# A change to a kernel

A Trainium2 kernel in Tile. Each change is traced through the code before it is run; then its result is given, and at the end why.

## The inputs

From the reference program:

~~~python
D_MODEL = 2048
BATCH = 1
SEQ = 256
DEPTH = 1
D_CONV = D_MODEL // 2
CONV_WIDTH = 3
N_HEADS = 16
N_KV_HEADS = 4
HEAD_DIM = 64
D_ATTN = N_HEADS * HEAD_DIM
D_KV = N_KV_HEADS * HEAD_DIM
WINDOW = 128
BLOCK = 128
ROPE_THETA = 10000.0
N_BRANCH = 2
D_FF = 5632
EPS = 1e-6
SPLIT_SIZES = (D_CONV, D_CONV, D_CONV, D_ATTN, D_KV, D_KV, D_MODEL, D_MODEL)
SPLIT_POINTS = tuple(int(p) for p in np.cumsum(SPLIT_SIZES)[:-1])
D_IN_PROJ = int(sum(SPLIT_SIZES))
kernel_name = "hybrid_gated_shortconv_swa_convffn"
_drawn_inputs = setup_inputs
def setup_inputs(seed: int = 0) -> dict:
    key = jax.random.key(seed)
    ks = jax.random.split(key, 16)
    f32 = jnp.float32
    def nrm(k, shape, fan_in):
        return jax.random.normal(k, shape, f32) * (fan_in ** -0.5)
    x = jax.random.normal(ks[0], (BATCH, SEQ, D_MODEL), f32)
    return {
        "x": x,
        "norm_mix_g": 1.0 + 0.02 * jax.random.normal(ks[1], (DEPTH, D_MODEL), f32),
        "w_in": nrm(ks[2], (DEPTH, D_MODEL, D_IN_PROJ), D_MODEL),
        "b_gate": 0.02 * jax.random.normal(ks[3], (DEPTH, N_BRANCH * D_MODEL), f32),
        "conv_a_w": nrm(ks[4], (DEPTH, CONV_WIDTH, D_CONV), CONV_WIDTH),
        "w_out_a": nrm(ks[5], (DEPTH, D_CONV, D_MODEL), D_CONV),
        "sink_logits": 0.5 * jax.random.normal(ks[6], (DEPTH, N_HEADS), f32),
        "w_o_attn": nrm(ks[7], (DEPTH, D_ATTN, D_MODEL), D_ATTN),
        "w_mix_out": nrm(ks[8], (DEPTH, D_MODEL, D_MODEL), D_MODEL),
        "norm_ffn_g": 1.0 + 0.02 * jax.random.normal(ks[9], (DEPTH, D_MODEL), f32),
        "ffn_w_up": nrm(ks[10], (DEPTH, D_MODEL, 2 * D_FF), D_MODEL),
        "ffn_conv_w": nrm(ks[11], (DEPTH, CONV_WIDTH, 2 * D_FF), CONV_WIDTH),
        "ffn_conv_b": 0.02 * jax.random.normal(ks[12], (DEPTH, 2 * D_FF), f32),
        "ffn_w_down": nrm(ks[13], (DEPTH, D_FF, D_MODEL), D_FF),
        "norm_final_g": 1.0 + 0.02 * jax.random.normal(ks[14], (D_MODEL,), f32),
    }
def setup_inputs(seed=0):
    import zlib
    import numpy as np
    out = dict(_drawn_inputs(seed))
    spreads = {}
    factors = {'norm_mix_g': 2.88,
     'b_gate': 8.0,
     'sink_logits': 64.0,
     'norm_ffn_g': 12.908,
     'ffn_conv_b': 13.439,
     'norm_final_g': 7.759}
    for name, (base, spread) in spreads.items():
        noise = np.random.default_rng([zlib.crc32(name.encode()), seed]).standard_normal(out[name].shape)
        drawn = base * np.exp(spread * noise) if base else spread * noise
        out[name] = __import__('jax').numpy.asarray(drawn.astype(out[name].dtype))
    for name, factor in factors.items():
        out[name] = (out[name] * factor).astype(out[name].dtype)
    return out
~~~

## The kernel

This version passes the check below.

~~~python
from contextlib import ExitStack
import concourse.bass as bass
import concourse.tile as tile
from concourse import mybir
from concourse._compat import with_exitstack
F32 = mybir.dt.float32
F32R = mybir.dt.float32r
AF = mybir.ActivationFunctionType
ALU = mybir.AluOpType
AX = mybir.AxisListType
PSUM = bass.MemoryType.PSUM
P = 128
D = 2048
T = 256
KT = D // P
D_CONV = 1024
HEADS = 16
HD = 64
D_FF = 5632
FT = D_FF // P
EPS = 1e-6
WINDOW = 128
THETA = 10000.0
CH = 8
V_GMIX = 0
V_GFFN = V_GMIX + KT
V_GFIN = V_GFFN + KT
V_BGATE = V_GFIN + KT
V_CONVA = V_BGATE + 2 * KT
V_FCW = V_CONVA + 3 * 8
V_FCB = V_FCW + 3 * 2 * FT
V_SINK = V_FCB + 2 * FT
V_END = V_SINK + HEADS
C_COS = 0
C_SIN = C_COS + T
C_MASK = C_SIN + T
C_ID = C_MASK + T
C_END = C_ID + P
PAIRS = [(t, 4 + t) for t in range(4)] + [(8 + t, 12 + t) for t in range(4)]
@with_exitstack
def hybrid_block_kernel(ctx: ExitStack, tc: tile.TileContext, xT, w_in, w_oa, w_o, w_mix, w_up, w_dn, vec, cst, out):
    nc = tc.nc
    ctx.enter_context(tc.manual_schedule())
    cpool = ctx.enter_context(tc.tile_pool(name="cpool", bufs=1))
    wpool = ctx.enter_context(tc.tile_pool(name="wpool", bufs=4))
    spool = ctx.enter_context(tc.tile_pool(name="spool", bufs=2))
    lin = ctx.enter_context(tc.tile_pool(name="lin", bufs=4, space=PSUM))
    aps = ctx.enter_context(tc.tile_pool(name="aps", bufs=1, space=PSUM))
    x = cpool.tile([P, KT, T], F32, tag="x", name="x")
    vt = cpool.tile([P, V_END], F32, tag="vt", name="vt")
    ct = cpool.tile([P, C_END], F32, tag="ct", name="ct")
    ones = cpool.tile([P, P], F32, tag="ones", name="ones")
    eps = cpool.tile([P, 1], F32, tag="eps", name="eps")
    nsink = cpool.tile([P, HEADS], F32, tag="nsink", name="nsink")
    ident = ct[:, C_ID : C_ID + P]
    def col(i):
        return vt[:, i : i + 1]
    def by_half(a):
        return a.rearrange("p (s h t) -> p h s t", s=2, h=2)
    box = {}
    def lazy(key, make):
        if key not in box:
            box[key] = make()
        return box[key]
    due, active = [], []
    now, count = [0], [0]
    def at(n, fn):
        due.append((n, count[0], fn))
        count[0] += 1
    def later(n, fn):
        at(now[0] + n, fn)
    def begin(fn, *args):
        g = fn(*args)
        if hasattr(g, "send") and next(g, 0) != 0:
            active.append(g)
    def step():
        for g in list(active):
            if next(g, 0) == 0:
                active.remove(g)
    def finish():
        while active:
            step()
    def run_due():
        step()
        while True:
            ready = sorted(d for d in due if d[0] <= now[0])
            if not ready:
                return
            due.remove(ready[0])
            begin(ready[0][2])
    FETCH, HI, LO = 6, 3, 2
    def run(groups):
        chunks = []
        for size, jobs, pre in groups:
            n = jobs[0][1]
            for k0 in range(0, n, size):
                for i, job in enumerate(jobs):
                    first = pre and (lambda stage, k0, kn, pre=pre, i=i: pre(stage, k0, kn, i))
                    chunks.append((job, k0, min(size, n - k0), first))
        raws, his, los, banks = {}, {}, {}, {}
        def fetch(c):
            (w, *_), k0, kn, pre = chunks[c]
            if pre is not None:
                pre(0, k0, kn)
            raws[c] = wpool.tile([P, CH, P], F32, tag="raw", name="raw", bufs=5)
            nc.sync.dma_start(raws[c][:, :kn, :], w[:, k0 : k0 + kn, :])
        def high(c):
            (_, _, _, _, *halves), k0, kn, pre = chunks[c]
            if pre is not None:
                pre(1, k0, kn)
            if halves:
                his[c] = lazy("last", lambda: cpool.tile([P, FT, P], F32R, tag="B", name="last"))[:, k0 : k0 + kn, :]
            else:
                his[c] = wpool.tile([P, CH, P], F32R, tag="whi", name="whi")
            nc.scalar.copy(his[c][:, :kn, :], raws[c][:, :kn, :])
        def low(c):
            _, k0, kn, pre = chunks[c]
            if pre is not None:
                pre(2, k0, kn)
            los[c] = wpool.tile([P, CH, P], F32R, tag="wlo", name="wlo", bufs=3)
            nc.vector.tensor_tensor(los[c][:, :kn, :], raws.pop(c)[:, :kn, :], his[c][:, :kn, :], op=ALU.subtract)
        nxt = 0
        for c, (job, k0, kn, _) in enumerate(chunks):
            while nxt <= c + FETCH:
                for fn, i in ((fetch, nxt), (high, nxt - FETCH + HI), (low, nxt - FETCH + LO)):
                    if 0 <= i < len(chunks):
                        fn(i)
                nxt += 1
            _, n, rhs, epi, *halves = job
            if k0 == 0:
                banks[id(job)] = lin.tile([P, 2 * T], F32, tag="ps", name="ps")
            ps = banks[id(job)]
            hi, lo = his.pop(c), los.pop(c)
            for k in range(k0, k0 + kn):
                a, i, last = rhs(k), k - k0, k == n - 1
                if not last and not (halves and k):
                    nc.tensor.matmul(ps, hi[:, i, :], a, start=k == 0, stop=False)
                nc.tensor.matmul(ps[:, 0:T], lo[:, i, :], a[:, 0:T], start=False, stop=False)
                if halves and k:
                    nc.tensor.matmul(by_half(ps)[:, 0], hi[:, i, :], by_half(a)[:, 0], start=False, stop=last)
                elif last:
                    nc.tensor.matmul(ps, hi[:, i, :], a, start=False, stop=True)
            now[0] += 1
            run_due()
            if k0 + kn == n:
                begin(epi, banks.pop(id(job)))
        finish()
    def split(dst, src):
        nc.scalar.copy(dst[:, 0:T], src)
        yield 1
        nc.vector.tensor_tensor(dst[:, T : 2 * T], src, dst[:, 0:T], op=ALU.subtract)
    def gsplit_hi(dst, src, g):
        nc.scalar.mul(dst[:, 0:T], src, g)
    def gsplit_lo(dst, src, g):
        nc.vector.scalar_tensor_tensor(dst[:, T : 2 * T], src, g, dst[:, 0:T], op0=ALU.mult, op1=ALU.subtract)
    def total(ps, dst=None):
        b = spool.tile([P, T], F32, tag="evb", name="evb")
        nc.scalar.copy(b, ps[:, T : 2 * T])
        yield 1
        if dst is None:
            dst = spool.tile([P, T], F32, tag="evt", name="evt")
        nc.vector.tensor_tensor(dst, ps[:, 0:T], b, op=ALU.add)
        return dst
    rr = {}
    def inv_rms(parts, r, tag="tp"):
        n = r.shape[-1]
        acc = aps.tile([P, 2 * T], F32, tag=tag, name="nps")[:, 0:n]
        for i, a in enumerate(parts):
            nc.tensor.matmul(acc, ones, a, start=i == 0, stop=i == len(parts) - 1)
        yield 1
        ln = spool.tile([P, T], F32, tag="evb", name="ln")[:, 0:n]
        nc.scalar.activation(ln, acc, AF.Ln, bias=eps)
        v = spool.tile([P, T], F32, tag="evt", name="nv")[:, 0:n]
        nc.vector.tensor_scalar(v, acc, EPS, None, op0=ALU.add)
        r0 = spool.tile([P, T], F32, tag="sq", name="r0")[:, 0:n]
        nc.scalar.activation(r0, ln, AF.Exp, scale=-0.5)
        yield 1
        t = spool.tile([P, T], F32, tag="evs", name="nt")[:, 0:n]
        nc.vector.tensor_tensor(t, r0, r0, op=ALU.mult)
        nc.vector.scalar_tensor_tensor(t, t, -0.5, v, op0=ALU.mult, op1=ALU.mult)
        nc.vector.scalar_tensor_tensor(r, t, 1.5, r0, op0=ALU.add, op1=ALU.mult)
    def new_r(name):
        rr["r"] = cpool.tile([P, T], F32, tag="r", name=name)
        return rr["r"]
    def conv3(dst, src, w0, w1, w2, bias):
        if bias is None:
            nc.scalar.mul(dst, src, w1)
        else:
            nc.scalar.activation(dst, src, AF.Identity, bias=bias, scale=w1)
        yield 1
        nc.vector.scalar_tensor_tensor(dst[:, 1:T], src[:, 0 : T - 1], w0, dst[:, 1:T], op0=ALU.mult, op1=ALU.add)
        nc.vector.scalar_tensor_tensor(
            dst[:, 0 : T - 1], src[:, 1:T], w2, dst[:, 0 : T - 1], op0=ALU.mult, op1=ALU.add
        )
    def sumsq(k, src, acc):
        sq = spool.tile([P, T], F32, tag="sq", name="sq") if k else acc
        nc.gpsimd.tensor_tensor(sq, src, src, op=ALU.mult)
        if k:
            nc.gpsimd.tensor_tensor(acc, acc, sq, op=ALU.add)
    nc.scalar.dma_start(vt[:, 0:V_BGATE], vec[:, 0:V_BGATE])
    nc.vector.memset(ones, 1.0 / D)
    nc.vector.memset(eps, EPS)
    nc.scalar.preload_act_table_set("natural_log_exp_and_others")
    xs = cpool.tile([P, KT, 2 * T], F32R, tag="A", name="xs")
    warm = aps.tile([P, 2 * T], F32, tag="av", name="warm")
    for _ in range(13):
        nc.tensor.matmul(warm[:, 0:P], ones, ones, start=True, stop=True)
    sq1 = cpool.tile([P, KT, T], F32, tag="B", name="sq1")
    def load_x(a, b):
        nc.sync.dma_start(x[:, a:b, :], xT[:, a:b, :])
    def pre_x(stage, k0, kn, i):
        if stage == 0:
            if k0 == 0:
                if i < 2:
                    load_x(2 * i, 2 * i + 2)
            if i == 2 and k0 < 12:
                load_x(k0 + kn, k0 + 2 * kn)
            if k0 == 12 and i == 3:
                nc.sync.dma_start(ct, cst)
                nc.sync.dma_start(vt[:, V_BGATE:], vec[:, V_BGATE:])
            return
        if i < 2:
            for k in range(k0 + 2 * i, k0 + 2 * i + 2):
                if stage == 1 and k % 2 == 0:
                    gsplit_hi(xs[:, k, :], x[:, k, :], col(V_GMIX + k))
                elif stage == 2:
                    if k % 2:
                        nc.vector.tensor_scalar(xs[:, k, 0:T], x[:, k, :], col(V_GMIX + k), None, op0=ALU.mult)
                    gsplit_lo(xs[:, k, :], x[:, k, :], col(V_GMIX + k))
        if i == 1 and stage == 1:
            nc.scalar.square(sq1[:, k0 : k0 + kn, :], x[:, k0 : k0 + kn, :])
            if 0 < k0 < 12:
                nc.gpsimd.tensor_tensor(sq1[:, 0:4, :], sq1[:, 0:4, :], sq1[:, k0 : k0 + kn, :], op=ALU.add)
    cs = {}
    def r1():
        nc.vector.tensor_tensor(sq1[:, 0:4, :], sq1[:, 0:4, :], sq1[:, 12:16, :], op=ALU.add)
        nc.vector.tensor_tensor(sq1[:, 0:2, :], sq1[:, 0:2, :], sq1[:, 2:4, :], op=ALU.add)
        yield 1
        yield 1
        yield from inv_rms([sq1[:, 0, :], sq1[:, 1, :]], new_r("r1"))
        for name, c in (("cos", C_COS), ("sin", C_SIN)):
            cs[name] = ct[:, c : c + T]
            nc.vector.tensor_tensor(cs[name], cs[name], rr["r"], op=ALU.mult)
        nc.vector.tensor_scalar(nsink, vt[:, V_SINK : V_SINK + HEADS], -1.0, None, op0=ALU.mult)
    p0 = ctx.enter_context(ExitStack())
    def scaled(ps, dst=None):
        t = yield from total(ps)
        if dst is None:
            dst = spool.tile([P, T], F32, tag="evs", name="evs")
        nc.vector.tensor_tensor(dst, t, rr["r"], op=ALU.mult)
        return dst
    p1 = p0.enter_context(tc.tile_pool(name="p1", bufs=1))
    qs = p1.tile([P, 4, 2, 2, T], F32R, tag="qs", name="qs")
    kh = p1.tile([P, 2, 2, T], F32R, tag="kh", name="kh")
    kl = p1.tile([P, 2, 2, T], F32R, tag="kl", name="kl")
    vtok = p1.tile([P, 2, T], F32, tag="vtok", name="vtok")
    def rope(raw):
        yield 1
        rot = p1.tile([P, 2, T], F32, tag="rot", name="rot")
        rcos = p1.tile([P, 2, T], F32, tag="rcos", name="rcos")
        for s, d in ((32, 0), (0, 32), (96, 64), (64, 96)):
            nc.sync.dma_start(rot[d : d + 32], raw[s : s + 32])
        for i in range(2):
            nc.vector.tensor_tensor(rcos[:, i, :], raw[:, i, :], cs["cos"], op=ALU.mult)
        yield 1
        yield 1
        two = p1.tile([P, 2, 2, T], F32, tag="two", name="two")
        for i in range(2):
            nc.vector.tensor_tensor(rot[:, i, :], rot[:, i, :], cs["sin"], op=ALU.mult)
        for e in range(2):
            h = slice(64 * e, 64 * e + 64)
            nc.vector.tensor_tensor(two[h, e], rcos[h], rot[h], op=ALU.add)
        yield 1
        for e in range(2):
            nc.sync.dma_start(two[64 - 64 * e : 128 - 64 * e, e], two[64 * e : 64 * e + 64, e])
        yield 1
        yield 1
        return two
    def rope_k(raw):
        two = yield from rope(raw)
        nc.scalar.copy(kh, two)
        yield 1
        nc.vector.tensor_tensor(kl, two, kh, op=ALU.subtract)
    def rope_q(raw, t):
        two = yield from rope(raw)
        q = qs[:, t // 2]
        nc.scalar.copy(q, two)
        yield 1
        for e in range(2):
            h = slice(64 - 64 * e, 128 - 64 * e)
            nc.vector.tensor_tensor(q[h, e], two[h, e], q[h, e], op=ALU.subtract)
    def epi_qk(i, ps):
        if i % 2 == 0:
            box["qk"] = p1.tile([P, 2, T], F32, tag="qkraw", name="qkraw", bufs=2)
        raw = box["qk"]
        yield from total(ps, raw[:, i % 2, :])
        if i == 1:
            yield 1
            yield from rope_k(raw)
        elif i % 2 == 1:
            yield from rope_q(raw, i - 3)
    def epi_v(i, ps):
        v = p1.tile([P, T], F32, tag="vraw", name="vraw", bufs=2)
        yield from scaled(ps, v)
        yield 1
        yield 1
        tp = aps.tile([P, 2, T], F32, tag="tp", name="vtp")
        for b in range(2):
            nc.tensor.transpose(tp[:, b, 0:P], v[:, b * P : (b + 1) * P], ident)
        yield 1
        nc.scalar.copy(vtok[:, :, i * P : (i + 1) * P], tp[:, :, 0:P])
    probs = {}
    mask = ct[:, C_MASK : C_MASK + T]
    def att_scores(t, e):
        kv = t // 4
        sc = aps.tile([P, 2, T], F32, tag=f"s{e}", name=f"s{e}")
        for n in range(2):
            q = qs[:, t // 2, e, t % 2, n * P : (n + 1) * P]
            nc.tensor.matmul(sc[:, n, :], q, kh[:, e, kv, :], start=True, stop=False)
            nc.tensor.matmul(sc[:, n, :], q, kl[:, e, kv, :], start=False, stop=True)
        h = PAIRS[t][e]
        sink, ns = col(V_SINK + h), nsink[:, h : h + 1]
        flat = sc.rearrange("p n t -> p (n t)")
        nc.vector.tensor_tensor(flat[:, P : 3 * P], flat[:, P : 3 * P], mask, op=ALU.add)
        st = p1.tile([P, 8], F32, tag="st", name="st", bufs=4)
        mx, nm, den, es = (st[:, 2 * i : 2 * i + 2] for i in range(4))
        nc.vector.tensor_reduce(mx, sc, axis=AX.X, op=ALU.max, negate=True)
        nc.vector.tensor_scalar(nm, mx, HD**-0.5, ns, op0=ALU.mult, op1=ALU.min)
        yield 1
        p = p1.tile([P, 2, T], F32, tag="p", name="p", bufs=3)
        for n in range(2):
            nc.scalar.activation(
                p[:, n, :], sc[:, n, :], AF.Exp, bias=nm[:, n : n + 1], scale=HD**-0.5, accum_out=den[:, n : n + 1]
            )
        nc.scalar.activation(es, nm, AF.Exp, bias=sink)
        yield 1
        nc.vector.tensor_tensor(den, den, es, op=ALU.add)
        nc.vector.reciprocal(den, den)
        for n in range(2):
            nc.vector.tensor_scalar(p[:, n, :], p[:, n, :], den[:, n : n + 1], None, op0=ALU.mult)
        probs[t, e] = p
    def att_turn(t, e):
        p = probs.pop((t, e))
        tp = aps.tile([P, 2, T], F32, tag="tp", name="ptp")
        for b in range(2):
            for n in range(2):
                nc.tensor.transpose(tp[:, b, n * P : (n + 1) * P], p[:, n, b * P : (b + 1) * P], ident)
        yield 1
        pT = p1.tile([P, 2, T], F32, tag="pT", name="pT", bufs=2)
        nc.scalar.copy(pT, tp)
        probs[t, e] = pT
    def att_out(t):
        kv = t // 4
        o = aps.tile([P, 2 * T], F32, tag="av", name="av")
        pT = [probs.pop((t, e)) for e in range(2)]
        for b in range(2):
            for e in range(2):
                v0 = 128 * kv + 64 * e
                nc.tensor.matmul(
                    o[64 * e : 64 * e + 64, 0:T], vtok[:, b, v0 : v0 + HD], pT[e][:, b, :], start=b == 0, stop=b == 1
                )
        yield 1
        yield from split(box["B"][:, 8 + t, :], o[:, 0:T])
    conv = {}
    def epi_conv(j, what, ps):
        z = p1.tile([P, T], F32, tag="cvz", name=f"cv{what}", bufs=4)
        conv[what] = z
        yield from scaled(ps, z)
        if what == "v":
            u = conv["c"]
            nc.vector.tensor_tensor(u, u, z, op=ALU.mult)
            yield 1
            y = p1.tile([P, T], F32, tag="cvz", name="cvy", bufs=4)
            conv["y"] = y
            yield from conv3(y, u, col(V_CONVA + j), col(V_CONVA + 8 + j), col(V_CONVA + 16 + j), None)
        elif what == "b":
            y = conv["y"]
            nc.vector.tensor_tensor(y, y, z, op=ALU.mult)
            yield 1
            yield from split(box["B"][:, j, :], y)
    xr = lambda k: xs[:, k, :]
    def start_b():
        box["B"] = cpool.tile([P, 16, 2 * T], F32R, tag="B", name="ya_att")
    first = []
    for i in range(2):
        first.append((w_in[i], KT, xr, lambda ps, i=i: epi_qk(i, ps)))
    for i in range(2):
        first.append((w_in[2 + i], KT, xr, lambda ps, i=i: epi_v(i, ps)))
    at(12, r1)
    groups = [(4, first, pre_x)]
    def single(w, n, rhs, epi, size=CH):
        return (size, [(w, n, rhs, epi)], None)
    for i in range(8):
        groups.append(single(w_in[4 + i], KT, xr, lambda ps, i=i: epi_qk(2 + i, ps)))
    for j in range(8):
        for w, what in enumerate("cvb"):
            groups.append(single(w_in[12 + 3 * j + w], KT, xr, lambda ps, j=j, what=what: epi_conv(j, what, ps)))
    at(16, start_b)
    for t in range(8):
        for n, fn in (
            (0, lambda t=t: att_scores(t, 0)),
            (3, lambda t=t: att_scores(t, 1)),
            (5, lambda t=t: att_turn(t, 0)),
            (8, lambda t=t: att_turn(t, 1)),
            (10, lambda t=t: att_out(t)),
        ):
            at(29 + 22 * t // 4 + n, fn)
    def start_gates():
        p0.close()
        p1b = p0.enter_context(tc.tile_pool(name="p1b", bufs=1))
        return p1b.tile([P, 2 * KT, T], F32, tag="gates", name="gates")
    def epi_gate(i, ps):
        z = yield from scaled(ps)
        yield 1
        gates = lazy("gates", start_gates)
        nc.scalar.activation(gates[:, i, :], z, AF.Sigmoid, bias=col(V_BGATE + i))
    def epi_ya(m, ps):
        t = yield from total(ps)
        gates = box["gates"]
        nc.vector.tensor_tensor(gates[:, m, :], gates[:, m, :], t, op=ALU.mult)
    merged = lambda: lazy("m", lambda: cpool.tile([P, KT, 2 * T], F32R, tag="A", name="ms"))
    hsplit = lambda: lazy("h", lambda: cpool.tile([P, KT, 2 * T], F32R, tag="B", name="hs"))
    def epi_yb(m, ps):
        gates = box["gates"]
        t = yield from total(ps)
        nc.vector.tensor_tensor(t, t, gates[:, KT + m, :], op=ALU.mult)
        nc.vector.tensor_tensor(t, t, gates[:, m, :], op=ALU.add)
        yield 1
        yield from split(merged()[:, m, :], t)
    acc2 = spool.tile([P, T], F32, tag="acc", name="acc2", bufs=1)
    def epi_mix(m, ps):
        yield 1
        for i in range(2):
            nc.vector.tensor_tensor(x[:, m, :], x[:, m, :], ps[:, i * T : i * T + T], op=ALU.add)
        yield 1
        gsplit_hi(hsplit()[:, m, :], x[:, m, :], col(V_GFFN + m))
        sumsq(m, x[:, m, :], acc2)
        if m == KT - 1:
            later(3, r2)
        yield 1
        gsplit_lo(hsplit()[:, m, :], x[:, m, :], col(V_GFFN + m))
    for i in range(2 * KT):
        groups.append(single(w_in[36 + i], KT, xr, lambda ps, i=i: epi_gate(i, ps)))
    for m in range(KT):
        groups.append(single(w_oa[m], 8, lambda k: box["B"][:, k, :], lambda ps, m=m: epi_ya(m, ps)))
        groups.append(single(w_o[m], 8, lambda k: box["B"][:, 8 + k, :], lambda ps, m=m: epi_yb(m, ps)))
    def outer_first(jobs, n):
        groups.append((4, jobs[:n], None))
        groups.extend((CH, [job], None) for job in jobs[n:])
    outer_first([(w_mix[m], KT, lambda k: merged()[:, k, :], lambda ps, m=m: epi_mix(m, ps)) for m in range(KT)], 3)
    def start_ffn():
        p0.close()
        box["p2"] = p0.enter_context(tc.tile_pool(name="p2", bufs=1))
        actA = cpool.tile([P, KT, 2 * T], F32R, tag="A", name="actA")
        actC = box["p2"].tile([P, FT - KT, 2 * T], F32R, tag="actC", name="actC")
        return actA, actC
    def act(k):
        actA, actC = box["act"]
        return actA[:, k, :] if k < KT else actC[:, k - KT, :]
    half = {}
    def r2():
        yield from inv_rms([acc2], new_r("r2"))
    def epi_up(i, which, ps):
        c = i + which * FT
        t = yield from scaled(ps)
        yield 1
        lazy("act", start_ffn)
        p2 = box["p2"]
        y = p2.tile([P, T], F32, tag=f"up{which}", name=f"up{which}", bufs=2)
        yield from conv3(y, t, col(V_FCW + c), col(V_FCW + 2 * FT + c), col(V_FCW + 4 * FT + c), col(V_FCB + c))
        if which == 0:
            yield 1
            s = p2.tile([P, T], F32, tag="sg", name="sg", bufs=2)
            half[i] = s
            nc.scalar.activation(s, y, AF.Sigmoid)
            yield 1
            nc.vector.tensor_tensor(s, s, y, op=ALU.mult)
        else:
            s = half.pop(i)
            nc.vector.tensor_tensor(s, s, y, op=ALU.mult)
            yield 1
            yield from split(act(i), s)
    def epi_dn(m, ps):
        yield 1
        if m == 0:
            box["acc3"] = spool.tile([P, T], F32, tag="acc", name="acc3", bufs=1)
            nc.scalar.preload_act_table_set("natural_log_exp_and_others")
        h = x[:, m, :]
        for i in range(2):
            nc.vector.tensor_tensor(h, h, ps[:, i * T : i * T + T], op=ALU.add)
        sumsq(m, h, box["acc3"])
        nc.scalar.mul(h, h, col(V_GFIN + m))
    def finale(ps):
        m, H = KT - 1, T // 2
        r, acc, hi = new_r("r3"), box["acc3"], box["last"]
        more = lin.tile([P, 2 * T], F32, tag="ps", name="more")[:, 0:T]
        def second(a, b):
            for k in range(a, b):
                nc.tensor.matmul(more, hi[:, k, :], by_half(act(k))[:, 1], start=k == 1, stop=k == FT - 1)
        def add(h, part):
            nc.vector.tensor_tensor(h, h, part, op=ALU.add)
        for half in range(2):
            cols = slice(half * H, half * H + H)
            h = x[:, m, cols]
            if half == 0:
                add(h, by_half(ps)[:, 0, 0])
                add(h, by_half(ps)[:, 0, 1])
                second(1, 16)
            else:
                add(h, more[:, 0:H])
                add(h, more[:, H : 2 * H])
            sq = spool.tile([P, T], F32, tag="sq", name="sq")[:, 0:H]
            nc.scalar.square(sq, h)
            for i, _ in enumerate(inv_rms([acc[:, cols], sq], r[:, cols], tag=("tp", "av")[half])):
                if half == 0 and i == 0:
                    second(16, FT)
                    add(x[:, m, H:T], by_half(ps)[:, 1, 0])
                    add(x[:, m, H:T], by_half(ps)[:, 1, 1])
            nc.scalar.mul(h, h, col(V_GFIN + m))
            for i, (a, b) in enumerate(((0, 1), (1, 4), (4, 8), (8, 12), (12, 16))):
                eng = nc.gpsimd if half == 0 and a == 8 else nc.vector
                y = x[:, a:b, cols]
                eng.tensor_tensor(y, y, r[:, cols].unsqueeze(1).to_broadcast([P, b - a, H]), op=ALU.mult)
                (nc.scalar if half and i % 2 else nc.sync).dma_start(out[half, :, a:b, :], y)
    jobs = []
    for i in range(FT):
        for which in range(2):
            epi = lambda ps, i=i, which=which: epi_up(i, which, ps)
            jobs.append((w_up[2 * i + which], KT, lambda k: hsplit()[:, k, :], epi))
    outer_first(jobs, 3)
    jobs = [(w_dn[m], FT, act, lambda ps, m=m: epi_dn(m, ps)) for m in range(KT - 1)]
    outer_first(jobs + [(w_dn[KT - 1], FT, act, finale, True)], 2)
    run(groups)
    assert not due, due
def _constants():
    import numpy as np
    half = HD // 2
    inv = np.float32(THETA) ** (-np.arange(half, dtype=np.float32) / np.float32(half))
    ang = (np.arange(T, dtype=np.float32)[:, None] * inv[None, :]).astype(np.float32).astype(np.float64)
    p = np.arange(P)
    c = np.zeros((P, C_END), np.float32)
    c[:, C_COS : C_COS + T] = np.cos(ang).T[p % half]
    sign = np.where(p % HD < half, -1.0, 1.0)[:, None]
    c[:, C_SIN : C_SIN + T] = sign * np.sin(ang).T[p % half]
    q, k = p[:, None], np.arange(P)[None, :]
    c[:, C_MASK : C_MASK + P] = np.where(k + P - q <= WINDOW, 0.0, -1e30)
    c[:, C_MASK + P : C_MASK + T] = np.where(q + P - k <= WINDOW, 0.0, -1e30)
    c[:, C_ID : C_ID + P] = np.eye(P)
    return c
def _layout(a):
    import numpy as np
    def tiles(w):
        k, n = w.shape
        return np.ascontiguousarray(w.reshape(k // P, P, n // P, P).transpose(2, 1, 0, 3))
    def cols(v):
        return v.reshape(-1, P).T
    w = a["w_in"][0]
    cv, dc = 3 * D_CONV, D_CONV
    q0, k0, v0, g0 = cv, cv + 1024, cv + 1280, cv + 1536
    heads = [h for pair in PAIRS for h in pair]
    order = list(range(k0, k0 + 256)) + list(range(v0, v0 + 256))
    for h in heads:
        order += range(q0 + HD * h, q0 + HD * (h + 1))
    for j in range(8):
        for base in (dc, 2 * dc, 0):
            order += range(base + P * j, base + P * (j + 1))
    order += range(g0, g0 + 2 * D)
    up = []
    for i in range(FT):
        up += list(range(P * i, P * (i + 1))) + list(range(D_FF + P * i, D_FF + P * (i + 1)))
    att = [HD * h + d for h in heads for d in range(HD)]
    f32 = np.float32
    vec = np.concatenate(
        [
            cols(a["norm_mix_g"][0]),
            cols(a["norm_ffn_g"][0]),
            cols(a["norm_final_g"]),
            cols(a["b_gate"][0]),
            cols(a["conv_a_w"][0]),
            cols(a["ffn_conv_w"][0]),
            cols(a["ffn_conv_b"][0]),
            np.broadcast_to(a["sink_logits"][0], (P, HEADS)),
        ],
        axis=1,
    )
    return {
        "xT": np.ascontiguousarray(a["x"][0].T.reshape(KT, P, T).transpose(1, 0, 2)),
        "w_in": tiles(w[:, order]),
        "w_oa": tiles(a["w_out_a"][0]),
        "w_o": tiles(a["w_o_attn"][0][att, :]),
        "w_mix": tiles(a["w_mix_out"][0]),
        "w_up": tiles(a["ffn_w_up"][0][:, up]),
        "w_dn": tiles(a["ffn_w_down"][0]),
        "vec": np.ascontiguousarray(vec),
        "cst": _constants(),
    }
def kernel(**inputs):
    import numpy as _np
    import concourse.bacc as _bacc
    import concourse.tile as _tile
    from concourse.bass_utils import run_bass_kernel_spmd as _run
    nc = _bacc.Bacc("TRN2", target_bir_lowering=False, num_devices=1)
    arrays, args = {}, []
    for name, a in _layout({k: _np.asarray(v) for k, v in inputs.items()}).items():
        arrays[f"in_{name}_dram"] = a
        args.append(nc.dram_tensor(f"in_{name}_dram", a.shape, F32, kind="ExternalInput").ap())
    args.append(nc.dram_tensor("out_0_dram", (2, P, KT, T // 2), F32, kind="ExternalOutput").ap())
    with _tile.TileContext(nc) as tc:
        hybrid_block_kernel(tc, *args)
    r = _run(nc, [arrays], core_ids=[0])
    o = r.results[0]["out_0_dram"]
    return _np.ascontiguousarray(o.transpose(0, 3, 2, 1)).reshape(1, T, D)
~~~

## The check

Each version is built for the chip and then run in the instruction-level simulator with its race detector on. The run must end, and the outputs must be finite and agree with the reference within bounds. A version can fail by a data race, a semaphore race, a deadlock, NaN or inf, wrong values, a read of memory that it has not written, or a refusal by the build. The simulator fills memory that was never written with NaN and refuses most reads of bytes that still belong to an earlier tile. Tile gives a tile its slot at its first write; tiles of one tag take their slots in the order in which the code first writes them, while other ready work may be reordered; a deadlock over slots is found when the kernel is built.

## Change 1, to the kernel above

~~~diff
--- before.py
+++ after.py
@@ -22,8 +22,8 @@
 WINDOW = 128
 THETA = 10000.0
 CH = 8
-V_GMIX = 0
-V_GFFN = V_GMIX + KT
+WIDE = 6
+V_GFFN = 0
 V_GFIN = V_GFFN + KT
 V_BGATE = V_GFIN + KT
 V_CONVA = V_BGATE + 2 * KT
@@ -38,7 +38,7 @@
 C_END = C_ID + P
 PAIRS = [(t, 4 + t) for t in range(4)] + [(8 + t, 12 + t) for t in range(4)]
 @with_exitstack
-def hybrid_block_kernel(ctx: ExitStack, tc: tile.TileContext, xT, w_in, w_oa, w_o, w_mix, w_up, w_dn, vec, cst, out):
+def hybrid_block_kernel(ctx: ExitStack, tc: tile.TileContext, xT, w_wide, w_in, w_oa, w_o, w_mix, w_up, w_dn, vec, cst, out):
     nc = tc.nc
     ctx.enter_context(tc.manual_schedule())
     cpool = ctx.enter_context(tc.tile_pool(name="cpool", bufs=1))
@@ -46,7 +46,8 @@
     spool = ctx.enter_context(tc.tile_pool(name="spool", bufs=2))
     lin = ctx.enter_context(tc.tile_pool(name="lin", bufs=4, space=PSUM))
     aps = ctx.enter_context(tc.tile_pool(name="aps", bufs=1, space=PSUM))
-    x = cpool.tile([P, KT, T], F32, tag="x", name="x")
+    xg = cpool.tile([P, KT + KT * T], F32, tag="x", name="x")
+    x = xg[:, KT:].rearrange("p (k t) -> p k t", t=T)
     vt = cpool.tile([P, V_END], F32, tag="vt", name="vt")
     ct = cpool.tile([P, C_END], F32, tag="ct", name="ct")
     ones = cpool.tile([P, P], F32, tag="ones", name="ones")
@@ -89,50 +90,68 @@
             due.remove(ready[0])
             begin(ready[0][2])
     FETCH, HI, LO = 6, 3, 2
+    bank_tags = {}
     def run(groups):
         chunks = []
-        for size, jobs, pre in groups:
+        for size, jobs, wide in groups:
             n = jobs[0][1]
+            if wide:
+                w, pre = wide
+                for k in range(n):
+                    stage = lambda s, k=k, pre=pre: pre(s, k)
+                    chunks.append((w[k], [(job, k) for job in jobs], stage))
+                continue
             for k0 in range(0, n, size):
-                for i, job in enumerate(jobs):
-                    first = pre and (lambda stage, k0, kn, pre=pre, i=i: pre(stage, k0, kn, i))
-                    chunks.append((job, k0, min(size, n - k0), first))
+                k1 = min(n, k0 + size)
+                for job in jobs:
+                    chunks.append((job[0][:, k0:k1, :], [(job, k) for k in range(k0, k1)], None))
         raws, his, los, banks = {}, {}, {}, {}
+        def pieces(c):
+            n = len(chunks[c][1])
+            return ((0, 2), (2, n)) if c == 0 else ((0, n),)
         def fetch(c):
-            (w, *_), k0, kn, pre = chunks[c]
+            w, blocks, pre = chunks[c]
             if pre is not None:
-                pre(0, k0, kn)
+                pre(0)
             raws[c] = wpool.tile([P, CH, P], F32, tag="raw", name="raw", bufs=5)
-            nc.sync.dma_start(raws[c][:, :kn, :], w[:, k0 : k0 + kn, :])
+            nc.sync.dma_start(raws[c][:, : len(blocks), :], w)
         def high(c):
-            (_, _, _, _, *halves), k0, kn, pre = chunks[c]
+            _, blocks, pre = chunks[c]
             if pre is not None:
-                pre(1, k0, kn)
+                pre(1)
+            (_, _, _, _, *halves), k0 = blocks[0]
             if halves:
-                his[c] = lazy("last", lambda: cpool.tile([P, FT, P], F32R, tag="B", name="last"))[:, k0 : k0 + kn, :]
+                last = lazy("last", lambda: cpool.tile([P, FT, P], F32R, tag="B", name="last"))
+                his[c] = last[:, k0 : k0 + len(blocks), :]
             else:
                 his[c] = wpool.tile([P, CH, P], F32R, tag="whi", name="whi")
-            nc.scalar.copy(his[c][:, :kn, :], raws[c][:, :kn, :])
+            for a, b in pieces(c):
+                nc.scalar.copy(his[c][:, a:b, :], raws[c][:, a:b, :])
         def low(c):
-            _, k0, kn, pre = chunks[c]
+            _, blocks, pre = chunks[c]
             if pre is not None:
-                pre(2, k0, kn)
+                pre(2)
             los[c] = wpool.tile([P, CH, P], F32R, tag="wlo", name="wlo", bufs=3)
-            nc.vector.tensor_tensor(los[c][:, :kn, :], raws.pop(c)[:, :kn, :], his[c][:, :kn, :], op=ALU.subtract)
+            raw = raws.pop(c)
+            for a, b in pieces(c):
+                nc.vector.tensor_tensor(los[c][:, a:b, :], raw[:, a:b, :], his[c][:, a:b, :], op=ALU.subtract)
         nxt = 0
-        for c, (job, k0, kn, _) in enumerate(chunks):
+        for c, (_, blocks, _) in enumerate(chunks):
             while nxt <= c + FETCH:
                 for fn, i in ((fetch, nxt), (high, nxt - FETCH + HI), (low, nxt - FETCH + LO)):
                     if 0 <= i < len(chunks):
                         fn(i)
                 nxt += 1
-            _, n, rhs, epi, *halves = job
-            if k0 == 0:
-                banks[id(job)] = lin.tile([P, 2 * T], F32, tag="ps", name="ps")
-            ps = banks[id(job)]
             hi, lo = his.pop(c), los.pop(c)
-            for k in range(k0, k0 + kn):
-                a, i, last = rhs(k), k - k0, k == n - 1
+            ended = []
+            for i, (job, k) in enumerate(blocks):
+                _, n, rhs, epi, *halves = job
+                if k == 0:
+                    tag = bank_tags.get(id(job))
+                    pool = aps if tag else lin
+                    banks[id(job)] = pool.tile([P, 2 * T], F32, tag=tag or "ps", name="ps")
+                ps = banks[id(job)]
+                a, last = rhs(k), k == n - 1
                 if not last and not (halves and k):
                     nc.tensor.matmul(ps, hi[:, i, :], a, start=k == 0, stop=False)
                 nc.tensor.matmul(ps[:, 0:T], lo[:, i, :], a[:, 0:T], start=False, stop=False)
@@ -140,10 +159,12 @@
                     nc.tensor.matmul(by_half(ps)[:, 0], hi[:, i, :], by_half(a)[:, 0], start=False, stop=last)
                 elif last:
                     nc.tensor.matmul(ps, hi[:, i, :], a, start=False, stop=True)
+                if last:
+                    ended.append(job)
             now[0] += 1
             run_due()
-            if k0 + kn == n:
-                begin(epi, banks.pop(id(job)))
+            for job in ended:
+                begin(job[3], banks.pop(id(job)))
         finish()
     def split(dst, src):
         nc.scalar.copy(dst[:, 0:T], src)
@@ -168,12 +189,11 @@
         for i, a in enumerate(parts):
             nc.tensor.matmul(acc, ones, a, start=i == 0, stop=i == len(parts) - 1)
         yield 1
-        ln = spool.tile([P, T], F32, tag="evb", name="ln")[:, 0:n]
-        nc.scalar.activation(ln, acc, AF.Ln, bias=eps)
+        r0 = spool.tile([P, T], F32, tag="sq", name="r0")[:, 0:n]
+        nc.scalar.activation(r0, acc, AF.Ln, bias=eps)
         v = spool.tile([P, T], F32, tag="evt", name="nv")[:, 0:n]
         nc.vector.tensor_scalar(v, acc, EPS, None, op0=ALU.add)
-        r0 = spool.tile([P, T], F32, tag="sq", name="r0")[:, 0:n]
-        nc.scalar.activation(r0, ln, AF.Exp, scale=-0.5)
+        nc.scalar.activation(r0, r0, AF.Exp, scale=-0.5)
         yield 1
         t = spool.tile([P, T], F32, tag="evs", name="nt")[:, 0:n]
         nc.vector.tensor_tensor(t, r0, r0, op=ALU.mult)
@@ -197,47 +217,42 @@
         nc.gpsimd.tensor_tensor(sq, src, src, op=ALU.mult)
         if k:
             nc.gpsimd.tensor_tensor(acc, acc, sq, op=ALU.add)
-    nc.scalar.dma_start(vt[:, 0:V_BGATE], vec[:, 0:V_BGATE])
     nc.vector.memset(ones, 1.0 / D)
     nc.vector.memset(eps, EPS)
     nc.scalar.preload_act_table_set("natural_log_exp_and_others")
     xs = cpool.tile([P, KT, 2 * T], F32R, tag="A", name="xs")
-    warm = aps.tile([P, 2 * T], F32, tag="av", name="warm")
-    for _ in range(13):
+    warm = aps.tile([P, 2 * T], F32, tag="tp", name="warm")
+    for _ in range(10):
         nc.tensor.matmul(warm[:, 0:P], ones, ones, start=True, stop=True)
     sq1 = cpool.tile([P, KT, T], F32, tag="B", name="sq1")
-    def load_x(a, b):
-        nc.sync.dma_start(x[:, a:b, :], xT[:, a:b, :])
-    def pre_x(stage, k0, kn, i):
+    x_pieces = {0: (0, 1), 1: (1, 2), 2: (2, 4), 4: (4, 6), 6: (6, 8), 8: (8, 12), 12: (12, 16)}
+    def pre_x(stage, k):
         if stage == 0:
-            if k0 == 0:
-                if i < 2:
-                    load_x(2 * i, 2 * i + 2)
-            if i == 2 and k0 < 12:
-                load_x(k0 + kn, k0 + 2 * kn)
-            if k0 == 12 and i == 3:
+            if k in x_pieces:
+                a, b = x_pieces[k]
+                cols = slice(KT + a * T if a else 0, KT + b * T)
+                nc.sync.dma_start(xg[:, cols], xT[:, cols])
+            if k == KT - 1:
                 nc.sync.dma_start(ct, cst)
-                nc.sync.dma_start(vt[:, V_BGATE:], vec[:, V_BGATE:])
-            return
-        if i < 2:
-            for k in range(k0 + 2 * i, k0 + 2 * i + 2):
-                if stage == 1 and k % 2 == 0:
-                    gsplit_hi(xs[:, k, :], x[:, k, :], col(V_GMIX + k))
-                elif stage == 2:
-                    if k % 2:
-                        nc.vector.tensor_scalar(xs[:, k, 0:T], x[:, k, :], col(V_GMIX + k), None, op0=ALU.mult)
-                    gsplit_lo(xs[:, k, :], x[:, k, :], col(V_GMIX + k))
-        if i == 1 and stage == 1:
-            nc.scalar.square(sq1[:, k0 : k0 + kn, :], x[:, k0 : k0 + kn, :])
-            if 0 < k0 < 12:
-                nc.gpsimd.tensor_tensor(sq1[:, 0:4, :], sq1[:, 0:4, :], sq1[:, k0 : k0 + kn, :], op=ALU.add)
+                nc.sync.dma_start(vt, vec)
+        elif stage == 1:
+            gsplit_hi(xs[:, k, :], x[:, k, :], xg[:, k : k + 1])
+            q = {5: 0, 9: 4, 13: 8, 15: 12}.get(k)
+            if q is not None:
+                nc.scalar.square(sq1[:, q : q + 4, :], x[:, q : q + 4, :])
+        else:
+            gsplit_lo(xs[:, k, :], x[:, k, :], xg[:, k : k + 1])
+            q = {11: 4, 14: 8}.get(k)
+            if q is not None:
+                nc.vector.tensor_tensor(sq1[:, 0:4, :], sq1[:, 0:4, :], sq1[:, q : q + 4, :], op=ALU.add)
     cs = {}
     def r1():
         nc.vector.tensor_tensor(sq1[:, 0:4, :], sq1[:, 0:4, :], sq1[:, 12:16, :], op=ALU.add)
-        nc.vector.tensor_tensor(sq1[:, 0:2, :], sq1[:, 0:2, :], sq1[:, 2:4, :], op=ALU.add)
-        yield 1
-        yield 1
-        yield from inv_rms([sq1[:, 0, :], sq1[:, 1, :]], new_r("r1"))
+        for n in (2, 1):
+            nc.vector.tensor_tensor(sq1[:, 0:n, :], sq1[:, 0:n, :], sq1[:, n : 2 * n, :], op=ALU.add)
+        yield 1
+        yield 1
+        yield from inv_rms([sq1[:, 0, :]], new_r("r1"))
         for name, c in (("cos", C_COS), ("sin", C_SIN)):
             cs[name] = ct[:, c : c + T]
             nc.vector.tensor_tensor(cs[name], cs[name], rr["r"], op=ALU.mult)
@@ -295,7 +310,6 @@
         raw = box["qk"]
         yield from total(ps, raw[:, i % 2, :])
         if i == 1:
-            yield 1
             yield from rope_k(raw)
         elif i % 2 == 1:
             yield from rope_q(raw, i - 3)
@@ -381,21 +395,35 @@
     xr = lambda k: xs[:, k, :]
     def start_b():
         box["B"] = cpool.tile([P, 16, 2 * T], F32R, tag="B", name="ya_att")
-    first = []
-    for i in range(2):
-        first.append((w_in[i], KT, xr, lambda ps, i=i: epi_qk(i, ps)))
-    for i in range(2):
-        first.append((w_in[2 + i], KT, xr, lambda ps, i=i: epi_v(i, ps)))
-    at(12, r1)
-    groups = [(4, first, pre_x)]
+    def after(n, epi):
+        def go(ps):
+            for _ in range(n):
+                yield 1
+            yield from epi(ps)
+        return go
+    def qk(i):
+        return lambda ps: epi_qk(i, ps)
+    def cv(j, what):
+        return lambda ps: epi_conv(j, what, ps)
+    first = [
+        (None, KT, xr, qk(0)),
+        (None, KT, xr, qk(1)),
+        (None, KT, xr, after(1, lambda ps: epi_v(0, ps))),
+        (None, KT, xr, after(1, lambda ps: epi_v(1, ps))),
+        (None, KT, xr, after(2, cv(0, "c"))),
+        (None, KT, xr, after(3, cv(0, "v"))),
+    ]
+    assert len(first) == WIDE
+    for job, tag in zip(first[3:], ("s0", "s1", "av")):
+        bank_tags[id(job)] = tag
+    at(14, r1)
+    groups = [(None, first, (w_wide, pre_x))]
     def single(w, n, rhs, epi, size=CH):
         return (size, [(w, n, rhs, epi)], None)
-    for i in range(8):
-        groups.append(single(w_in[4 + i], KT, xr, lambda ps, i=i: epi_qk(2 + i, ps)))
-    for j in range(8):
-        for w, what in enumerate("cvb"):
-            groups.append(single(w_in[12 + 3 * j + w], KT, xr, lambda ps, j=j, what=what: epi_conv(j, what, ps)))
-    at(16, start_b)
+    rest = [qk(2 + i) for i in range(8)] + [cv(0, "b")] + [cv(j, what) for j in range(1, 8) for what in "cvb"]
+    for i, epi in enumerate(rest):
+        groups.append(single(w_in[i], KT, xr, epi))
+    at(20, start_b)
     for t in range(8):
         for n, fn in (
             (0, lambda t=t: att_scores(t, 0)),
@@ -404,7 +432,7 @@
             (8, lambda t=t: att_turn(t, 1)),
             (10, lambda t=t: att_out(t)),
         ):
-            at(29 + 22 * t // 4 + n, fn)
+            at(29 + 21 * t // 4 + n, fn)
     def start_gates():
         p0.close()
         p1b = p0.enter_context(tc.tile_pool(name="p1b", bufs=1))
@@ -440,7 +468,7 @@
         yield 1
         gsplit_lo(hsplit()[:, m, :], x[:, m, :], col(V_GFFN + m))
     for i in range(2 * KT):
-        groups.append(single(w_in[36 + i], KT, xr, lambda ps, i=i: epi_gate(i, ps)))
+        groups.append(single(w_in[len(rest) + i], KT, xr, lambda ps, i=i: epi_gate(i, ps)))
     for m in range(KT):
         groups.append(single(w_oa[m], 8, lambda k: box["B"][:, k, :], lambda ps, m=m: epi_ya(m, ps)))
         groups.append(single(w_o[m], 8, lambda k: box["B"][:, 8 + k, :], lambda ps, m=m: epi_yb(m, ps)))
@@ -558,10 +586,13 @@
     cv, dc = 3 * D_CONV, D_CONV
     q0, k0, v0, g0 = cv, cv + 1024, cv + 1280, cv + 1536
     heads = [h for pair in PAIRS for h in pair]
-    order = list(range(k0, k0 + 256)) + list(range(v0, v0 + 256))
+    wide = list(range(k0, k0 + 256)) + list(range(v0, v0 + 256))
+    wide += list(range(dc, dc + P)) + list(range(2 * dc, 2 * dc + P))
+    order = []
     for h in heads:
         order += range(q0 + HD * h, q0 + HD * (h + 1))
-    for j in range(8):
+    order += range(0, P)
+    for j in range(1, 8):
         for base in (dc, 2 * dc, 0):
             order += range(base + P * j, base + P * (j + 1))
     order += range(g0, g0 + 2 * D)
@@ -570,9 +601,9 @@
         up += list(range(P * i, P * (i + 1))) + list(range(D_FF + P * i, D_FF + P * (i + 1)))
     att = [HD * h + d for h in heads for d in range(HD)]
     f32 = np.float32
+    x = a["x"][0].T.reshape(KT, P, T).transpose(1, 0, 2)
     vec = np.concatenate(
         [
-            cols(a["norm_mix_g"][0]),
             cols(a["norm_ffn_g"][0]),
             cols(a["norm_final_g"]),
             cols(a["b_gate"][0]),
@@ -584,7 +615,8 @@
         axis=1,
     )
     return {
-        "xT": np.ascontiguousarray(a["x"][0].T.reshape(KT, P, T).transpose(1, 0, 2)),
+        "xT": np.concatenate([cols(a["norm_mix_g"][0]), x.reshape(P, KT * T)], axis=1),
+        "w_wide": np.ascontiguousarray(w[:, wide].reshape(KT, P, WIDE, P)),
         "w_in": tiles(w[:, order]),
         "w_oa": tiles(a["w_out_a"][0]),
         "w_o": tiles(a["w_o_attn"][0][att, :]),
~~~

### Trace

1. Hunks in order.
- Constants: `V_GMIX` is removed, `WIDE = 6`, and `vt` shrinks by 16 columns.
- `xg` [P, 16+4096] holds the gains and `x`.
- `run`: chunks become block lists, the wide group has one chunk per k, and banks are chosen via `bank_tags`.
- `inv_rms`: Ln and Exp both go into `r0` (tag sq).
- `warm` moves to tag tp. `pre_x` is rewritten, `vt` is loaded at fetch(15), and `r1` folds to one part.
- `epi_qk` loses a yield.
- Six wide jobs, four of them with delayed epilogues, the last three with tags s0/s1/av; `at(14, r1)`, `at(20, start_b)`, attention spacing 21/4.
- Gate index `len(rest)+i`; host layouts changed.

2. Layout. `w[:, wide]` is [2048, 768], reshaped to (16,128,6,128), so `w[k]` is [P,6,P]. The blocks are k0, k1, v0, v1, c0, v-conv0, matching `first`. `order` has 8 q tiles, b0, 21 conv tiles and 32 gate tiles; `rest` has 8+1+21 = 30 entries. The V_ offsets match the shortened `vec`. The x pieces cover columns 0 to 4112, and piece 0 includes the gains.

3. `pre_x`. fetch(k) runs at nxt=k, high(k) at k+3 and low(k) at k+4, so the piece holding x[k] is always issued before high(k). The squares at k=5, 9, 13, 15 cover q=0, 4, 8, 12, all loaded earlier. The add at low(11) follows the square at high(9), and the add at low(14) follows high(13). high(15) is nxt=18, c=12, and `r1` fires at now=14 (c=13), after it. `vt` and `ct` load at c=9; their first reads are in `r1`.

4. Clock. Chunk c sets now=c+1, `step()` advances the active generators, then due items begin, then epilogues begin. `r1` runs as follows.
- now14: adds.
- 15: second yield.
- 16: `new_r`, matmul into tp.
- 17: Ln, `v`, Exp.
- 18: `t`, `r`, scaling of cos and sin.

`rr["r"]` and `cs` therefore get their final writes traced at now18.

5. Wide epilogues begin after `run_due` at now16; `r1` comes first in `active`.
- qk0: `b` (evb#1) at 16, add at 17.
- qk1: evb#2 at 16. At 17 it adds, enters `rope` and yields. At 18 `cs["cos"]` is read, after `r1` has stepped in the same pass, so the dropped yield is safe by list order.
- v0, v1: `b` at 17 (evb#3, #4), after the reads of #1 and #2 were traced earlier in that step. At 18 `total` adds and `scaled` reads `rr["r"]`, already written by `r1` at the head of the step.
- cv c: `z` and `b` (evb#5) at 18, after v0's add; scaled at 19.
- cv v: `b` (evb#6) at 19; at 20 scaled and `u*z` with `conv["c"]` complete; `y` at 21, conv3 finished at 22.

6. Slot cycles on two-slot tags. In evt, `nv` (17) is read at 18 by `r1`. v0's evt takes the second slot, and v1's evt reuses `nv`'s slot after its reader. Chunk 16 has 8 blocks and chunk 17 ends q0, whose epilogue begins at now18 after the step. That is evb#6 in true order, which corrects step 5. It waits on #4, whose reader (v1's add) was traced at 18. At 19, cv c reads #5, then cv v allocates #7 into #5's slot, then q0 reads #6. q1 allocates at 20 after that. Every release precedes its reuse in trace order. Dropping `ln` is what keeps evb at two live tiles at now17.

7. PSUM. lin has 4 banks and aps has tp, av, s0, s1, for 8 in total. The s0/s1 tiles [P,512] and [P,2,256] are both 2 KiB.
- Three wide jobs use lin, and q0 (chunk 16) takes the fourth slot.
- q1 (chunk 18) reuses qk0's bank, read at 17. q2 (chunk 20) reuses qk1's, and q3 reuses v0's, read at 18.
- s0, s1 and av are freed at 18, 19 and 20, long before now29.
- tp: warm, then nps (matmul at 16, reads at 17), then vtp.
- Both v generators reach the transposes at now20. The timing is 18 scaled and yield, 19 yield, 20 transposes, 21 copy.

8. Does the shared single tp slot deadlock? At now20, v0 allocates `tp` and transposes, then v1 allocates `tp` and transposes, while v0's `nc.scalar.copy(vtok..., tp...)` is traced only at 21. In the passing version the two v jobs ended in separate chunks: v0 began at 15 and v1 at 16. There v0 transposed at 18 and copied at 19, ahead of v1's transposes at 19. Now both carry `after(1, ...)`, and v1's first write is traced before the reader that releases the slot.

9. Is there a cycle? v1's transpose on PE waits for v0's copy on ACT. That copy needs only v0's transposes, which are earlier on PE, plus the ACT instructions ahead of it. What is traced between v1's transposes and v0's copy includes the following.
- At now20, q1's epilogue: the ACT copy of q1's bank, whose matmuls (chunk 19) precede the transposes.
- At c=20: high(23), needing a whi slot (4 bufs: 23 reuses 19, already consumed by PE), and low(22), reusing wlo 19.
- Chunk 20's matmuls, which come after the transposes on PE.
- At step 21, qk1's rope, ahead in `active`. Its timing is 18 rcos, 19 yield, 20 two, 21 sync DMAs, so it has no ACT work.

Then v0's copy. Nothing on ACT ahead of it depends on PE work after v1's transposes. With program order per engine the wait resolves: PE stalls, ACT copies, and the slot frees. What `manual_schedule` does when an allocation is traced before the release is not in the printed lines, and the Trainium skill does not say.

10. qkraw (2 bufs). The k tile is read by rope at 18, q0/q1's tile is allocated at 18, and q2's at 22. rot, rcos and two have one buffer each.
- k rope: rcos 18, two 20, DMAs 21, kh at 23, kl at 24.
- q1 rope: begin 20, yield at 21, rot/rcos at 22, `two` written at 24, after qk1's kl read in the same step.

Dropping the yield makes this line up.

11. Attention. q pair j ends at now 20+4j, and `qs` is complete at 28+4j. t=0 runs at 29; t=2 at 39 needs 32; t=6 at 60 needs 40. The last item is 29+36+10=75 and finishes at 77. `rest` ends at now76, the first gate ends at 78, and `start_gates` closes p1 at 80. The last cv b finishes at 79, before that. cv0 b ends at chunk 33 with `conv["y"]` from now22. Tag cvz holds c, v, y, b in 4 slots, unchanged in sequence. `start_b` at 20 follows the `sq1` reads.

12. Operands. The in-place Exp and the `xg[:, k:k+1]` pointer scalars are fp32 SBUF, and Tile orders them. SBUF growth is nil.

13. Weighing. Indices, first writes and banks all close. The riskiest new access is v1's transpose into tag tp, traced before v0's copy out of it. It closes because `nc.scalar.copy(vtok...)` depends on nothing behind the stalled transpose. A strictly sequential allocator could still report a deadlock at build, but the printed lines show no cycle. The forecast is a pass, with deadlock as the alternative.

Verdict before the run: it passes the check (chance of passing: 57 in 100).

### Result

The version passed the check. It also gave the right result on a Trainium2 chip.

## Why change 1 passed

A near version deadlocked:

~~~text
DeadlockException: Deadlock detected!
Tile ln_501 (needed by I-502, InstActivation from kernel.py::193) is waiting for a slot of tag 'evb' of pool 'spool' (bufs=2); all of that tag's slots are held by evb_474, evb_476.
Tile ps_570 (needed by I-571, InstMatmult from kernel.py::156) is waiting for a slot of tag 'ps' (without tag= or offset=, a tile's tag is its name) of pool 'lin' (bufs=4); all of that tag's slots are held by ps_144, ps_147, ps_150, ps_484.
If the tiles on a line above must be live at the same time, raise bufs= for their tag or give some of them another tag.
  line 641, in kernel: with _tile.TileContext(nc) as tc:
~~~

From that version to this one:

~~~diff
--- before.py
+++ after.py
@@ -190,10 +190,9 @@
             nc.tensor.matmul(acc, ones, a, start=i == 0, stop=i == len(parts) - 1)
         yield 1
-        ln = spool.tile([P, T], F32, tag="evb", name="ln")[:, 0:n]
-        nc.scalar.activation(ln, acc, AF.Ln, bias=eps)
+        r0 = spool.tile([P, T], F32, tag="sq", name="r0")[:, 0:n]
+        nc.scalar.activation(r0, acc, AF.Ln, bias=eps)
         v = spool.tile([P, T], F32, tag="evt", name="nv")[:, 0:n]
         nc.vector.tensor_scalar(v, acc, EPS, None, op0=ALU.add)
-        r0 = spool.tile([P, T], F32, tag="sq", name="r0")[:, 0:n]
-        nc.scalar.activation(r0, ln, AF.Exp, scale=-0.5)
+        nc.scalar.activation(r0, r0, AF.Exp, scale=-0.5)
         yield 1
         t = spool.tile([P, T], F32, tag="evs", name="nt")[:, 0:n]
~~~

At `now` 16 all six wide jobs end together, and the epilogues of `qk(0)` and `qk(1)` each write a `b` tile, filling both `evb` slots. At 17 `r1` steps first, ahead of the VectorE adds in `total` that free them.

The protecting line is `nc.scalar.activation(r0, acc, AF.Ln, bias=eps)`: Ln goes to tag `sq`, Exp runs in place, and no third `evb` tile is needed before those adds.

In the near version `ln_501` waits on `evb`, held by `evb_474` and `evb_476`, likely those two `b` tiles. The message states the rule: tiles live together need enough `bufs` or another tag.

The message does not print the closing edge. Likely `nc.vector.tensor_scalar(v, acc, EPS, ...)` is ordered after Ln, since both read the `tp` bank, and the Trainium skill's "PSUM — Partial Sum Buffer" says reads by two engines of one bank and quadrant collide. The freeing adds come after it on VectorE. The `ps_570` wait likely follows: the stalled add also frees a `lin` bank.

The kernel before change 1 has `ln` in `evb` too. There the jobs ended one per chunk and `at(12, r1)` put Ln at 15, when the first `b` had been read at 14 and one slot was free.

The trace in hindsight. Step 6 decided it: "Dropping `ln` is what keeps evb at two live tiles at now17", which matches the near version's message. It did not trace the cycle, and step 13 ranked the `tp` slot above it.

Step 5 is false in "cv v: `b` (evb#6) at 19": that tile is the seventh, because q0's epilogue takes the sixth at 18. Step 6 corrected this.

Step 9 rested on unprinted behaviour of `manual_schedule`. The build settles that doubt: v1's transposes into `tp`, traced before v0's copy out, wait without deadlock. Step 10's "Dropping the yield makes this line up" is not run with the yield kept.

To carry over. When a change makes several epilogues start in the same step, count the live tiles of each two-slot tag step by step in `active` order, including scratch tiles of helpers such as `inv_rms`. For any write traced before its slot's release, check whether the releasing reader sits behind an instruction that waits on that write.
